# A change to a kernel

A Trainium2 kernel in raw Bass. Each change is traced through the code before it is run; then its result is given, and at the end why.

## The inputs

From the reference program:

~~~python
D_MODEL = 1024
BATCH = 1
SEQ = 512
DEPTH = 1
NSA_HEADS = 8
NSA_KV_HEADS = 2
HEAD_DIM = 64
NSA_WIDTH = NSA_HEADS * HEAD_DIM
KV_WIDTH = NSA_KV_HEADS * HEAD_DIM
POOL_WIDTH = D_MODEL - NSA_WIDTH
POOL_GROUPS = 4
POOL_GROUP_DIM = POOL_WIDTH // POOL_GROUPS
POOL_WINDOWS = (2, 4, 8, 16)
N_GATES = 3 * NSA_HEADS
IN_WIDTH = NSA_WIDTH + 6 * KV_WIDTH + N_GATES + POOL_WIDTH
CMP_BLOCK = 32
CMP_STRIDE = 16
CMP_HIDDEN = 256
SLC_BLOCK = 64
SLC_COUNT = 16
WINDOW = 512
Q_BLOCK = 128
NEG = -1e30
FORCE = 1e6
N_BUCKETS = 32
MAX_DISTANCE = 128
PEER_HEADS = 8
PEER_KEYS = 128
PEER_EXPERTS = PEER_KEYS * PEER_KEYS
PEER_QDIM = 256
PEER_TOPK = 16
TOKEN_CHUNK = 128
ALPHA = (2 * DEPTH) ** 0.25
BETA = (8 * DEPTH) ** -0.25
LN_EPS = 1e-5
kernel_name = "nsa_pool_peer_hybrid_deepnorm"
_drawn_inputs = setup_inputs
def setup_inputs(seed: int = 0) -> dict:
    key = jax.random.key(seed)
    ks = jax.random.split(key, 24)
    nrm = jax.random.normal
    L, D = DEPTH, D_MODEL
    f = CMP_BLOCK * HEAD_DIM
    return {
        "x": nrm(ks[0], (BATCH, SEQ, D), jnp.float32),
        "w_in": nrm(ks[1], (L, D, IN_WIDTH), jnp.float32) * D ** -0.5,
        "rel_table": nrm(ks[2], (N_BUCKETS, NSA_HEADS), jnp.float32) * 0.5,
        "cmp_pe_k": nrm(ks[3], (L, CMP_BLOCK, HEAD_DIM), jnp.float32) * 0.1,
        "cmp_pe_v": nrm(ks[4], (L, CMP_BLOCK, HEAD_DIM), jnp.float32) * 0.1,
        "cmp_k_w1": nrm(ks[5], (L, f, CMP_HIDDEN), jnp.float32) * f ** -0.5,
        "cmp_k_w2": nrm(ks[6], (L, CMP_HIDDEN, HEAD_DIM), jnp.float32) * CMP_HIDDEN ** -0.5,
        "cmp_v_w1": nrm(ks[7], (L, f, CMP_HIDDEN), jnp.float32) * f ** -0.5,
        "cmp_v_w2": nrm(ks[8], (L, CMP_HIDDEN, HEAD_DIM), jnp.float32) * CMP_HIDDEN ** -0.5,
        "pool_w": nrm(ks[9], (L, POOL_GROUPS, POOL_GROUP_DIM, POOL_GROUP_DIM), jnp.float32) * POOL_GROUP_DIM ** -0.5,
        "pool_scale": 1.0 + 0.02 * nrm(ks[10], (L, POOL_WIDTH), jnp.float32),
        "w_out": nrm(ks[11], (L, D, D), jnp.float32) * (D ** -0.5) * BETA,
        "ln1_g": 1.0 + 0.02 * nrm(ks[12], (L, D), jnp.float32),
        "ln1_b": 0.02 * nrm(ks[13], (L, D), jnp.float32),
        "peer_wq": nrm(ks[14], (L, D, PEER_HEADS * PEER_QDIM), jnp.float32) * D ** -0.5,
        "peer_subkeys": nrm(ks[15], (L, 2, PEER_KEYS, PEER_QDIM // 2), jnp.float32) * (PEER_QDIM // 2) ** -0.5,
        "peer_u": nrm(ks[16], (L, PEER_EXPERTS, D), jnp.float32) * D ** -0.5,
        "peer_v": nrm(ks[17], (L, PEER_EXPERTS, D), jnp.float32) * BETA,
        "ln2_g": 1.0 + 0.02 * nrm(ks[18], (L, D), jnp.float32),
        "ln2_b": 0.02 * nrm(ks[19], (L, D), jnp.float32),
    }
def setup_inputs(seed=0):
    import zlib
    import numpy as np
    out = dict(_drawn_inputs(seed))
    spreads = {}
    factors = {'cmp_pe_k': 16.272, 'pool_scale': 2.671, 'ln2_g': 8.469, 'ln2_b': 8.28}
    for name, (base, spread) in spreads.items():
        noise = np.random.default_rng([zlib.crc32(name.encode()), seed]).standard_normal(out[name].shape)
        drawn = base * np.exp(spread * noise) if base else spread * noise
        out[name] = __import__('jax').numpy.asarray(drawn.astype(out[name].dtype))
    for name, factor in factors.items():
        out[name] = (out[name] * factor).astype(out[name].dtype)
    return out
~~~

## The kernel

This version passes the check below. Parts that the changes do not touch are left out, as marked.

~~~python
from contextlib import ExitStack
import numpy as np
import concourse.bass as bass
from concourse import mybir
P = 128
T = 512
D = 1024
TT = T // P
KC = D // P
HEADS, GROUPS, DH = 8, 2, 64
PAIRS = HEADS // GROUPS
UNITS = GROUPS * TT
CMP_BLOCK, CMP_STRIDE, CMP_HIDDEN = 32, 16, 256
N_CMP = (T - CMP_BLOCK) // CMP_STRIDE + 1
# ... lines 15 to 19 left out
PEER_HEADS, SIDES, TOPK = 8, 2, 16
N_EXP = 128
ALPHA = 2 ** 0.25
LN_EPS = 1e-5
LOWEST, HIGHEST = -3.0e38, 3.0e38
ACT_SCALE = 16.0
W_SCALE = 128.0
GATE_SCALE = 256.0
# ... lines 28 to 33 stand in the diff
AX_X = mybir.AxisListType.X
PROJ = ["kc0", "kc1", "vc0", "vc1", "vslc", "vwin", "kslc", "kwin",
        "q0", "q1", "q2", "q3", "z0", "z1", "z2", "z3"]
N_PROJ = len(PROJ)
WOUT_CHUNKS = [4, 5, 6, 7, 0, 1, 2, 3]
FIRST_WOUT = N_PROJ
FIRST_WQ = FIRST_WOUT + KC
FIRST_U = FIRST_WQ + PEER_HEADS * SIDES
FIRST_V = FIRST_U + N_EXP
N_TILES = FIRST_V + N_EXP
# ... lines 44 to 49 stand in the diff
N_SEG = TT + 1
# ... lines 51 to 56 stand in the diff
GATE_CMP = 0
def n_cmp(i):
    return (i + 1) * P // CMP_STRIDE - 1
def layer(nc, x, xT, stream, w_gates, rel, rel_neg, onehot, w1, w2k, w2v, pe_kv, pool_w, pool_scale,
          inv_cnt, row_ok, ln1_g, ln1_b, subkeys, ln2_g, ln2_b, eye, iota_h, iota16, out,
          frev_d, act_d, w_d, res_d):
    ctx, front, first, attn, peer, stage_a, stage_b = (ExitStack() for _ in range(7))
    def sb(name, shape, dt=F32, scope=ctx):
        return scope.enter_context(nc.sbuf_tensor(name, shape, dt))
# ... lines 66 to 73 stand in the diff
    iota_t = sb("iota_t", [P, P], F16)
    iota16_t = sb("iota16_t", [P, TOPK])
    ln_stats = sb("ln_stats", [P, 2, 6])
# ... lines 77 to 125 left out
    c_hi = sb("c_hi", [P, KC, T], F16, front)
    c_lo = sb("c_lo", [P, KC, T], F16, front)
    lng = sb("lng", [P, D], F32, front)
    lnb = sb("lnb", [P, D], F32, front)
    res = sb("res", [P, TT, D], F32, front)
    front.close()
# ... lines 132 to 152 stand in the diff
    w_in_t = sb("w_in_t", [P, RAW, 2 * P], F32, stage_b)
    g_f = sb("g_f", [P, 2, T], F32, stage_b)
    g_hi = sb("g_hi", [P, 2, T], F16, stage_b)
    g_lo = sb("g_lo", [P, 2, T], F16, stage_b)
    lng2 = sb("lng2", [P, D], F32, stage_b)
    lnb2 = sb("lnb2", [P, D], F32, stage_b)
# ... lines 159 to 164 left out
    subk_t = wv[:, 5 * T:5 * T + 2 * P].rearrange("p (s k) -> p s k", s=2)
    top_v = wv[:, 6 * T:6 * T + TT * TOPK].rearrange("p (t k) -> p t k", t=TT)
# ... lines 167 to 172 stand in the diff
    x_hi_done, x_lo_done = sem("x_hi_done"), sem("x_lo_done")
    early_in, frev_ps, frev_sb, frev_out, bias_in = (
        sem(s) for s in ("early_in", "frev_ps", "frev_sb", "frev_out", "bias_in"))
    cmp_w_in, pe_in, consts_in, res_in = sem("cmp_w_in"), sem("pe_in"), sem("consts_in"), sem("res_in")
    zeroed = sem("zeroed")
    evac = sem("evac")
    gates_ps, gates_exp, gates_done = sem("gates_ps"), sem("gates_exp"), sem("gates_done")
    hid_ps, hid_b_done, hid_done = sem("hid_ps"), sem("hid_b_done"), sem("hid_done")
    kv_ps, kv_done = sem("kv_ps"), sem("kv_done")
    res_ready, y_done, pool_ps, pool_hi, pool_lo = (
        sem(s) for s in ("res_ready", "y_done", "pool_ps", "pool_hi", "pool_lo"))
    q_ready, bias_ready = sem("q_ready"), sem("bias_ready")
    s_done = sem("s_done")
    x_done = sem("x_done")
    e_done = sem("e_done")
    r_done = sem("r_done")
    t_done = sem("t_done")
    pt_act, pt_dve = sem("pt_act"), sem("pt_dve")
    pv_done = sem("pv_done")
    oT_hi, oT_free = sem("oT_hi"), sem("oT_free")
    mix_done = sem("mix_done")
    ln_var, ln_std, ln_norm, ln_out = sem("ln_var"), sem("ln_std"), sem("ln_norm"), sem("ln_out")
    hT_ps, hT_hi, hT_lo = sem("hT_ps"), sem("hT_hi"), sem("hT_lo")
    res_alpha, res_out, subk_in = sem("res_alpha"), sem("res_out"), sem("subk_in")
# ... lines 197 to 203 stand in the diff
    act_back = [sem(f"act_back{s}") for s in range(RAW)]
    g_done, g_hi_done, g_lo_done = sem("g_done"), sem("g_hi_done"), sem("g_lo_done")
    ln2_in, res_back, out_saved = sem("ln2_in"), sem("res_back"), sem("out_saved")
    block = ctx.enter_context(nc.Block())
    def num(b, i):
        return b + STEP * i
    def turn(b, i):
        return b // RAW + (STEP // RAW) * i + 1
# ... lines 212 to 214 left out
    def _(sp):
        def load_tile(b, i=0):
            sp.dma_start(raw[:, b % RAW], stream[num(b, i)]).then_inc(raw_in[b % RAW], 16)
        def next_tile(b, i=0):
            sp.wait_ge(lo_done, num(b, i) + 1)
            load_tile(b + RAW, i)
# ... lines 221 to 223 left out
        for c in range(4):
            sp.dma_start(xT_t[:, 2 * c:2 * c + 2], xT[:, 2 * c:2 * c + 2]).then_inc(x_in[c], 16)
            if c < RAW:
# ... lines 227 to 232 left out
        sp.dma_start(frev_d, frev[:].unsqueeze(1).to_broadcast([HEADS, P, FREV])).then_inc(frev_out, 16)
# ... lines 234 to 258 left out
        with sp.Fori(0, Q_LOOPS) as i:
            for k in range(STEP):
                next_tile(FIRST_WQ + Q_STRAIGHT + k, i)
        def save_act(m, i=0):
            sp.wait_ge(act_done, num(m, i) + 1)
            sp.dma_start(act_d[num(m, i)], act_out[:, m % RAW]).then_inc(act_saved[m % RAW], 16)
        def save_w(tt, st, quarter):
            i1 = (N_EXP // SEG_STEPS) * st + 8 * quarter
            sp.dma_start(w_d[:, bass.ds(i1, 8), tt * P:(tt + 1) * P],
                         w_buf[:, bass.ds(i1, 8), tt % 2, :]).then_inc(w_saved[tt], 16)
        def step(seg, st, m0=0):
            base = seg * SEG_TILES
            for k in range(STEP):
                next_tile(FIRST_U + base + k, st)
# ... lines 273 to 278 left out
        for seg in range(N_SEG):
            if seg == 0:
                step(0, 0)
                with sp.Fori(1, SEG_STEPS) as st:
# ... lines 283 to 289 stand in the diff
                for m in (seg * SEG_TILES + SEG, seg * SEG_TILES + SEG + 1):
                    next_tile(FIRST_U + m)
                    save_act(m - 1)
        save_act(N_EXP - 1)
        def load_g(m, i=0):
            s = m % RAW
            sp.dma_start(act_in[:, s], act_d[num(m, i)]).then_inc(act_back[s], 16)
            sp.dma_start(w_in_t[:, s], w_d[:, num(m, i)]).then_inc(act_back[s], 16)
        for s in range(2):
# ... lines 299 to 305 stand in the diff
        sp.dma_start(lnb2[:], ln2_b).then_inc(ln2_in, 16)
        def v_body(m, i=0):
            next_tile(FIRST_V + m, i)
            sp.wait_ge(g_done, num(m, i) + 1)
            load_g(m + RAW, i)
        with sp.Fori(0, V_LOOPS) as i:
            for k in range(STEP):
                v_body(k, i)
        for m in range(V_LOOPS * STEP, N_EXP - RAW):
            v_body(m)
        sp.wait_ge(g_done, N_EXP)
        sp.dma_start(res2, res_d.rearrange("(t p) d -> p t d", p=P)).then_inc(res_back, 16)
        for tt in range(TT):
            sp.wait_ge(ln_out, TT + tt + 1)
            sp.dma_start(out[tt * P:(tt + 1) * P, :], res2[:, tt]).then_inc(out_saved, 16)
        sp.wait_ge(out_saved, 16 * TT)
    @block.scalar
# ... lines 323 to 338 stand in the diff
            if name[:2] in ("kc", "vc"):
                kv, g = int(name[0] == "v"), int(name[2])
                two = ps[:].rearrange("p (t o) -> p t o", o=2)
                nc.scalar.activation(cmp_in[0:DH, kv, g, :], two[0:DH, :, 0], ACTF.Copy, scale=UNSCALE)
                done = nc.scalar.activation(cmp_in[DH:P, kv, g, :], two[DH:P, :, 1], ACTF.Copy,
                                            scale=UNSCALE)
            elif name[0] == "z":
                done = nc.scalar.activation(zp[:, int(name[1]), PAD:], ps[:], ACTF.Copy, scale=UNSCALE)
            elif name[0] == "q":
                done = nc.scalar.activation(qT[:, int(name[1]), :], ps[:], ACTF.Copy,
                                            scale=UNSCALE * DH ** -0.5)
            else:
                dst = {"kslc": kT_slc[:], "kwin": kT_win[:],
                       "vslc": v_slc[:].rearrange("p t d -> p (t d)"),
                       "vwin": v_win[:].rearrange("p t d -> p (t d)")}[name]
# ... lines 354 to 360 stand in the diff
                nc.scalar.activation(gates[:].rearrange("p t b h -> p t (b h)"),
                                     bank[4][:, 0:TT * 3 * HEADS].rearrange("p (t n) -> p t n", t=TT),
                                     ACTF.Exp, scale=-1.0).then_inc(gates_exp, 1)
                act.wait_ge(hid_b_done, 1)
                for kv in range(2):
                    for mh in range(2):
                        o = (2 * kv + mh) * 3 * N_CMP
                        done = nc.scalar.activation(
                            hid[:, kv, mh].rearrange("p g n -> p (g n)"), bank[2][:, o:o + 2 * N_CMP],
                            ACTF.Gelu, bias=hid_b[:, 2 * kv + mh:2 * kv + mh + 1])
                done.then_inc(hid_done, 1)
            if b == 10:
                act.wait_ge(kv_ps, 1)
                nc.scalar.copy(kT_cmp[0:DH, :], bank[3][0:DH, 0:N_CMP])
                nc.scalar.copy(kT_cmp[DH:P, :], bank[3][DH:P, N_CMP:2 * N_CMP])
                nc.scalar.copy(v_cmp[:].rearrange("n g d -> n (g d)"),
                               bank[3][0:N_CMP, 64:64 + GROUPS * DH]).then_inc(kv_done, 1)
        def exps(u, j):
# ... lines 379 to 382 left out
            if i == 0:
                for c in range(TT):
                    nc.scalar.activation(probs_c[:, c, 0:n_cmp(c)], neg_xc[:, c, 0:n_cmp(c)], ACTF.Exp,
                                         scale=-1.0, bias=neg_max_c[:, c:c + 1],
                                         accum_out=row_sum_c[:, c:c + 1])
            n = (i + 1) * P
            for br in (SLC, WIN):
                done = nc.scalar.activation(probs[:, par, br, 0:n], neg_x[:, par, br, 0:n], ACTF.Exp,
                                            scale=-1.0, bias=neg_max[:, par, br:br + 1],
                                            accum_out=row_sum[:, par, br:br + 1])
            done.then_inc(e_done, 1)
        def copy_pT(u, j):
# ... lines 395 to 398 left out
            nc.scalar.copy(probsT[:, par, SLC, 0:(i + 1) * P], bank[5][:, 0:(i + 1) * P])
            nc.scalar.copy(probsT[:, par, WIN, 0:(i + 1) * P],
                           bank[6][:, 0:(i + 1) * P]).then_inc(pt_act, 1)
        with act.Fori(0, PAIRS) as j:
# ... lines 403 to 408 left out
            nc.scalar.activation(c_hi[:, j, :], bank[7][:], ACTF.Copy, scale=ACT_SCALE).then_inc(oT_hi, 1)
        for g in range(POOL_GROUPS):
            act.wait_ge(pool_ps, g + 1)
# ... lines 412 to 418 stand in the diff
                                 bias=eps_t[:]).then_inc(ln_std, 1)
        for s in range(TT + 2):
            if s < TT:
                ln_sqrt(s, s)
            if s >= 2:
                tt = s - 2
                act.wait_ge(hT_ps, tt + 1)
                for half, ps in enumerate(banks_of(tt)):
                    done = nc.scalar.activation(
                        a_hi[:, 4 * half:4 * half + 4, tt * P:(tt + 1) * P],
                        ps[:].rearrange("p (c t) -> p c t", c=4), ACTF.Copy, scale=ACT_SCALE)
                done.then_inc(hT_hi, 1)
# ... lines 431 to 437 stand in the diff
            nc.scalar.activation(q_s[:, hs % 2], bank[b % 2][:], ACTF.Copy,
                                 scale=UNSCALE).then_inc(q_done, 1)
            if hs >= 1:
                copy_sim(hs - 1, i)
        def copy_sim(hs, i=0):
            act.wait_ge(sim_ps, num(hs, i) + 1)
            if hs >= 2:
                act.wait_ge(top_done, num(hs, i) - 1)
            nc.scalar.copy(sim[:, hs % 2].rearrange("p t k -> p (t k)"),
                           bank[5 + hs % 2][:]).then_inc(sim_sb, 1)
        for hs in range(Q_STRAIGHT):
            query(hs)
        with act.Fori(0, Q_LOOPS) as i:
            for k in range(STEP):
                query(Q_STRAIGHT + k, i)
        copy_sim(PEER_HEADS * SIDES - 1)
# ... lines 454 to 460 stand in the diff
            nc.scalar.activation(act_out[:, m % RAW], bank[b % 2][:], ACTF.Gelu,
# ... lines 462 to 478 stand in the diff
                with act.Fori(1, SEG_STEPS) as st:
                    step(0, st, True)
            else:
                if seg >= 3:
                    act.wait_ge(w_saved[seg - 3], 16 * 16)
# ... lines 484 to 492 stand in the diff
            nc.scalar.activation(g_hi[:, m % 2], g_f[:, m % 2], ACTF.Copy,
# ... lines 494 to 500 stand in the diff
                v_body(k, i)
        for m in range(V_LOOPS * STEP, N_EXP - 1):
            v_body(m)
        for tt in range(TT):
            ln_sqrt(tt, TT + tt)
    @block.vector
    def _(dve):
# ... lines 508 to 514 stand in the diff
                                                  op0=ALU.mult, op1=ALU.subtract)
        nc.vector.memset(eps_t[:], LN_EPS)
        for c in range(4):
# ... lines 518 to 530 stand in the diff
                dve.wait_ge(hid_ps, 1)
                ps = bank[2][:, 0:12 * N_CMP].rearrange("p (a g n) -> p a g n", a=4, g=3)
                nc.vector.tensor_copy(hid_b[:], ps[:, :, GROUPS, 0]).then_inc(hid_b_done, 1)
            if b == 9:
                gv = gates[:].rearrange("p t b h -> p (t b h)")
                dve.wait_ge(gates_exp, 1)
                nc.vector.tensor_scalar(gv, gv, 1.0, None, ALU.add)
# ... lines 538 to 540 left out
                nc.vector.tensor_scalar(gates[:, 0, GATE_CMP], gates[:, 0, GATE_CMP], row_ok_t[:], None, ALU.mult)
                dve.drain()
        def bias_max(u, j):
# ... lines 544 to 551 left out
            if i == 0:
                for c in range(TT):
                    c0 = T - (c + 1) * P + CMP_BLOCK - 1
                    nc.vector.tensor_tensor_reduce(
                        out=neg_xc[:, c, 0:n_cmp(c)], in0=bank[4][:, 32 * c:32 * c + n_cmp(c)],
                        in1=bias_cur[:, g, c0:c0 + CMP_STRIDE * (n_cmp(c) - 1) + 1:CMP_STRIDE],
                        scale=-1.0, scalar=HIGHEST, op0=ALU.add, op1=ALU.min,
# ... lines 559 to 565 left out
        def rescale(u, j):
# ... lines 567 to 586 left out
            for br in (SLC, WIN):
                done = nc.vector.tensor_scalar(probs[:, par, br, 0:n], probs[:, par, br, 0:n],
                                               row_scale[:, par, 1, br:br + 1], None, ALU.mult)
# ... lines 590 to 596 left out
        dve.sem_inc(oT_free, 1)
        with dve.Fori(0, PAIRS) as j:
# ... lines 599 to 607 left out
        for g in range(POOL_GROUPS):
            dve.wait_ge(pool_hi, g + 1)
# ... lines 610 to 616 stand in the diff
                h = slice(half * T, (half + 1) * T)
                nc.vector.scalar_tensor_tensor(out=r[:, tt, h], in0=ps[:], scalar=unscale, in1=r[:, tt, h],
                                               op0=ALU.mult, op1=ALU.add)
# ... lines 620 to 624 left out
        def ln_normal(r, tt, n):
# ... lines 626 to 628 left out
            nc.vector.tensor_scalar(r[:, tt], r[:, tt], ln_mv[:, tt, 0:1], ln_rstd[:, tt, 1:2],
                                    ALU.subtract, ALU.mult).then_inc(ln_norm, 1)
# ... lines 631 to 643 left out
        def top_keys(hs, i=0):
            s = sim[:, hs % 2]
            dve.wait_ge(sim_sb, num(hs, i) + 1)
# ... lines 647 to 661 left out
            head = hs // SIDES + (STEP // SIDES) * i
            for dst, src in ((picks_v, top_v), (picks_i, top_i)):
                done = nc.vector.tensor_copy(
                    dst[:, :, bass.ds(head, 1), hs % SIDES, :].rearrange("p t o k -> p t (o k)"), src)
# ... lines 666 to 672 stand in the diff
            query(hs)
        with dve.Fori(0, Q_LOOPS) as i:
            for k in range(STEP):
                query(Q_STRAIGHT + k, i)
        top_keys(PEER_HEADS * SIDES - 1)
        def best_pairs(tt, st, sub):
# ... lines 679 to 687 stand in the diff
            dve.drain()
            nc.vector.max(best_v[:, 8:16], r)
# ... lines 690 to 695 left out
        def expert_ids(tt, st, sub):
            h = bass.ds(2 * st + sub, 1)
# ... lines 698 to 700 left out
            sides = [P, SIDES * TOPK, TOPK]
            nc.vector.tensor_tensor(eq[:].rearrange("p s k a -> p (s k) a"),
                                    best_ab[:].rearrange("p s k -> p (s k)").unsqueeze(2).to_broadcast(sides),
# ... lines 704 to 730 stand in the diff
                if seg < TT and k in (0, 3):
                    best_pairs(seg, st, k // 3)
# ... lines 733 to 735 left out
        for seg in range(N_SEG):
            with dve.Fori(0, SEG_STEPS) as st:
# ... lines 738 to 744 stand in the diff
                nc.vector.reciprocal(gsum[:, 1], gsum[:, 0])
                dve.drain()
                nc.vector.scalar_tensor_tensor(
# ... lines 748 to 761 stand in the diff
            nc.vector.tensor_tensor(g_f[:, m % 2, 0:2 * P], act_in[:, s, 0:2 * P], w_in_t[:, s], ALU.mult)
            nc.vector.tensor_tensor(
                g_f[:, m % 2, 2 * P:].rearrange("p (b t) -> p b t", b=2),
                act_in[:, s, 2 * P:].rearrange("p (b t) -> p b t", b=2),
                w_buf[:, bass.ds(num(m, i), 1)].rearrange("p o b t -> p (o b) t"), ALU.mult).then_inc(g_done, 1)
        def g_low(m, i=0):
            dve.wait_ge(g_hi_done, num(m, i) + 1)
# ... lines 769 to 775 stand in the diff
        with dve.Fori(0, V_LOOPS) as i:
            for k in range(STEP):
                v_body(k, i)
        for m in range(V_LOOPS * STEP, N_EXP - 1):
            v_body(m)
        dve.wait_ge(res_back, 16)
        for tt in range(TT + 1):
# ... lines 783 to 787 left out
    def _(pool):
# ... lines 789 to 793 left out
        def copy_cur(g, j):
            rows = slice(g * DH, (g + 1) * DH)
            nc.gpsimd.tensor_copy(q_cur[rows, :], qT[rows, bass.ds(j, 1), :].rearrange("p o t -> p (o t)")
# ... lines 797 to 811 left out
        for g, window in enumerate(POOL_WINDOWS):
            src, shift, w = zp[:, g], 1, 0
            while shift < window:
                nc.gpsimd.tensor_tensor(win[:, w, PAD:], src[:, PAD:], src[:, PAD - shift:PAD + T - shift], ALU.add)
                pool.drain()
                src, w, shift = win[:, w], 1 - w, 2 * shift
            nc.gpsimd.tensor_tensor(win[:, w, PAD:], src[:, PAD:], inv_t[:, g], ALU.mult)
# ... lines 819 to 821 left out
        with pool.Fori(0, PAIRS - 1) as j:
# ... lines 823 to 828 left out
        for tt in range(TT):
            nc.gpsimd.tensor_scalar(res[:, tt], res[:, tt], ALPHA, 1.0, ALU.mult, ALU.mult)
            pool.drain()
        pool.sem_inc(res_ready, 1)
        def ln_affine(r, g, b, tt, n):
            pool.wait_ge(ln_norm, n + 1)
            nc.gpsimd.tensor_tensor(r[:, tt], r[:, tt], g[:], ALU.mult)
            pool.drain()
            nc.gpsimd.tensor_tensor(r[:, tt], r[:, tt], b[:], ALU.add)
# ... lines 838 to 843 stand in the diff
    @block.tensor
    def _(pe):
        mm = nc.tensor.matmul
        def three(ps, w_h, w_l, r_h, r_l, start, stop):
            mm(ps, w_h, r_h, start=start, stop=False)
# ... lines 849 to 855 stand in the diff
                    pe.wait_ge(x_lo_done, c // 2 + 1)
                cols = slice(c * P, (c + 1) * P)
                done = three(ps, w_hi[:, s, cols], w_lo[:, s, cols], a_hi[:, c], a_lo[:, c],
# ... lines 859 to 874 stand in the diff
                for lhs, rhs in ((l_hi, w_hi), (l_hi, w_lo), (l_lo, w_hi)):
                    for half in range(2):
                        done = mm(banks_of(tt)[half][:], lhs[:, toks], rhs[:, s, half * T:(half + 1) * T],
                                  start=start and rhs is w_hi and lhs is l_hi, stop=stop and lhs is l_lo)
# ... lines 879 to 882 left out
            else:
                done.then_inc(tile_used, 1)
        pe.wait_ge(early_in, 16 * 3)
        for half in range(2):
            done = mm(bank[5 + half][0:HEADS, 0:FREV // 2], rel_t[:],
# ... lines 888 to 926 left out
        def scores(u, j):
# ... lines 928 to 941 left out
            mm(bank[2 + par][:, 0:n], q, kT_win[rows, 0:n], start=True, stop=True).then_inc(s_done, 1)
# ... lines 943 to 956 left out
        def outputs(u, j):
            g, i, par = u // TT, u % TT, u % 2
            cols = slice(g * DH, (g + 1) * DH)
            ps = bank[7][cols, i * P:(i + 1) * P]
# ... lines 961 to 980 left out
        for g in range(POOL_GROUPS):
            pe.wait_ge(y_done, g + 1)
            mm(bank[g][:], pool_wt[:, g], zp[:, g, PAD:], start=True, stop=True).then_inc(pool_ps, 1)
# ... lines 984 to 988 left out
        pe.drain().then_inc(tile_used, 1)
        for tt in range(TT):
# ... lines 991 to 995 left out
        def similarities(hs, i=0):
            pe.wait_ge(q_done, num(hs, i) + 1)
            if hs >= 2:
                pe.wait_ge(sim_sb, num(hs, i) - 1)
            for tt in range(TT):
                toks = slice(tt * P, (tt + 1) * P)
                done = mm(bank[5 + hs % 2][:, toks], q_s[:, hs % 2, toks], subk_t[:, hs % SIDES],
                          start=True, stop=True)
            done.then_inc(sim_ps, 1)
        def query(hs, i=0):
            if hs >= 2:
                pe.wait_ge(q_done, num(hs, i) - 1)
            wT_times_aT(FIRST_WQ + hs, i)
            if hs >= 1:
                similarities(hs - 1, i)
        pe.wait_ge(hT_lo, TT)
        pe.wait_ge(subk_in, 16)
        for hs in range(Q_STRAIGHT):
            query(hs)
        with pe.Fori(0, Q_LOOPS) as i:
# ... lines 1016 to 1022 stand in the diff
            else:
                pe.wait_ge(q_done, PEER_HEADS * SIDES - 1 + m)
# ... lines 1025 to 1036 stand in the diff
                experts(seg * SEG_TILES + k, st, later)
                if seg >= 1:
                    for q in GROUPS_AT[k]:
                        retrieval(seg - 1, st, q)
        for seg in range(N_SEG):
            if seg == 0:
                step(0, 0)
                with pe.Fori(1, SEG_STEPS) as st:
                    step(0, st, True)
            else:
                with pe.Fori(0, SEG_STEPS) as st:
                    step(seg, st)
            if seg < N_SEG - 1:
                experts(seg * SEG_TILES + SEG)
                pe.wait_ge(pick_done, seg + 1)
                for row in range(3):
                    done = nc.tensor.transpose(bank[4][:, row * P:(row + 1) * P],
                                               pick3[:, row].rearrange("p h k -> p (h k)"), ident[:])
                done.then_inc(pickT_ps, 1)
                experts(seg * SEG_TILES + SEG + 1)
        pe.wait_ge(act_done, N_EXP)
        def v_tile(m, i=0, start=False, stop=False):
            pe.wait_ge(g_lo_done, num(m, i) + 1)
# ... lines 1060 to 1162 left out
~~~

## The check

Each version is built for the chip and then run in the instruction-level simulator with its race detector on. The run must end, and the outputs must be finite and agree with the reference within bounds. A version can fail by a data race, a semaphore race, a deadlock, NaN or inf, wrong values, a read of memory that it has not written, or a refusal by the build. The simulator fills memory that was never written with NaN and refuses most reads of bytes that still belong to an earlier tile. The race detector takes semaphore waits and drains, with what follows from them, as order. Queue order serves between TensorE's matmuls and transposes, except in the row-tile case below; on another engine it does not order a compute instruction's write after an earlier compute instruction's read, whatever the distance. It also counts as data races, when nothing orders them, two engines on one PSUM bank and 32-partition quadrant, reads included; two matmuls from different row tiles of one tiling mode into one bank and quadrant; and two Pool instructions in which different Q7 cores both read or both write the same 16 partitions, the cores being counted from each operand's start partition. A wait on an engine's compute instruction covers its earlier compute instructions. Most reads of SBUF or PSUM bytes last written under another tensor's name are refused, padding included.

## Change 1, to the kernel above

~~~diff
--- before.py
+++ after.py
@@ -28,6 +28,7 @@
 UNSCALE = 1.0 / (ACT_SCALE * W_SCALE)
 FREV = 640
 RAW = 3
+SPLIT = 3
 STEP = 6
 F32, F16, U32 = mybir.dt.float32, mybir.dt.float16, mybir.dt.uint32
 ALU, ACTF = mybir.AluOpType, mybir.ActivationFunctionType
@@ -44,6 +45,7 @@
 Q_STRAIGHT = (PEER_HEADS * SIDES) % STEP
 Q_LOOPS = (PEER_HEADS * SIDES) // STEP
 V_LOOPS = (N_EXP - RAW) // STEP
+AHEAD = SPLIT - 1
 SEG_STEPS = 4
 SEG = SEG_STEPS * STEP
 SEG_TILES = SEG + 2
@@ -51,6 +53,7 @@
 TOK_STEP = P // SEG_STEPS
 GROUP = 4
 STEP_GROUPS = TOK_STEP // GROUP
+RING = 4
 GROUPS_AT = [[0], [1], [2, 3], [4], [5], [6, 7]]
 assert SEG * N_SEG + 2 * TT == N_EXP
 SLC, WIN = range(2)
@@ -66,8 +69,8 @@
     def sem(name):
         return ctx.enter_context(nc.semaphore(name))
     raw = sb("raw", [P, RAW, D])
-    w_hi = sb("w_hi", [P, 2, D], F16)
-    w_lo = sb("w_lo", [P, 2, D], F16)
+    w_hi = sb("w_hi", [P, SPLIT, D], F16)
+    w_lo = sb("w_lo", [P, SPLIT, D], F16)
     a_hi = sb("a_hi", [P, KC, T], F16)
     a_lo = sb("a_lo", [P, KC, T], F16)
     ident = sb("ident", [P, P])
@@ -132,21 +135,21 @@
     w_buf = sb("w_buf", [P, N_EXP, 2, P], F32, peer)
     picks_v = sb("picks_v", [P, TT, PEER_HEADS, SIDES, TOPK], F32, stage_a)
     picks_i = sb("picks_i", [P, TT, PEER_HEADS, SIDES, TOPK], F32, stage_a)
-    cand = sb("cand", [P, TOPK, TOPK], F32, stage_a)
-    cand_r = sb("cand_r", [P, TOPK, TOPK], F32, stage_a)
     best_v = sb("best_v", [P, TOPK], F32, stage_a)
     best_i = sb("best_i", [P, TOPK], U32, stage_a)
     best_ab = sb("best_ab", [P, SIDES, TOPK], U32, stage_a)
     eq = sb("eq", [P, SIDES, TOPK, TOPK], F32, stage_a)
-    eq_i = sb("eq_i", [P, SIDES, TOPK, TOPK], F32, stage_a)
+    cand, cand_r = eq[:, 0], eq[:, 1]
     score = sb("score", [P, PEER_HEADS, TOPK], F32, stage_a)
     gsum = sb("gsum", [P, 2, PEER_HEADS], F32, stage_a)
     pick3 = sb("pick3", [P, 3, PEER_HEADS, TOPK], F32, stage_a)
     pickT = sb("pickT", [P, 4, P], F32, stage_a)
     gate_h = sb("gate_h", [P, P], F16, stage_a)
-    pick_cur = sb("pick_cur", [P, 4, TOK_STEP], F32, stage_a)
-    oh2 = sb("oh2", [P, 2, GROUP, P], F16, stage_a)
-    oh1 = sb("oh1", [P, 2, GROUP, 2, P], F16, stage_a)
+    pick_cur = sb("pick_cur", [P, 2, TOK_STEP], F32, stage_a)
+    gate_cur = sb("gate_cur", [P, TOK_STEP], F32, stage_a)
+    oh2 = sb("oh2", [P, RING, GROUP, P], F16, stage_a)
+    eq1 = sb("eq1", [P, RING, GROUP, P], F16, stage_a)
+    oh1 = sb("oh1", [P, RING, 2, GROUP, P], F16, stage_a)
     act_out = sb("act_out", [P, RAW, T], F32, stage_a)
     stage_a.close()
     act_in = sb("act_in", [P, RAW, T], F32, stage_b)
@@ -167,6 +170,7 @@
     top_i = wv[:, 6 * T + P:6 * T + P + TT * TOPK].bitcast(U32).rearrange("p (t k) -> p t k", t=TT)
     res2 = wv[:, 0:TT * D].rearrange("p (t d) -> p t d", t=TT)
     bank = [ctx.enter_context(nc.psum_tensor(f"bank{i}", [P, 512], F32)) for i in range(8)]
+    w_bank = [bank[i] for i in (2, 3, 5, 6)]
     raw_in = [sem(f"raw_in{s}") for s in range(RAW)]
     hi_done, lo_done, tile_used = sem("hi_done"), sem("lo_done"), sem("tile_used")
     x_in = [sem(f"x_in{c}") for c in range(4)]
@@ -197,7 +201,8 @@
     q_done, sim_ps, sim_sb, top_done = sem("q_done"), sem("sim_ps"), sem("sim_sb"), sem("top_done")
     score_done, exp_done, pick_done, pickT_ps, pickT_free = (
         sem(s) for s in ("score_done", "exp_done", "pick_done", "pickT_ps", "pickT_free"))
-    oh_done, wbank_done, wbank_free = (sem(s) for s in ("oh_done", "wbank_done", "wbank_free"))
+    eq_done, oh_hi_done, oh_lo_done, pickT_done, wbank_done, wbank_free = (
+        sem(s) for s in ("eq_done", "oh_hi_done", "oh_lo_done", "pickT_done", "wbank_done", "wbank_free"))
     w_saved = [sem(f"w_saved{s}") for s in range(2)]
     act_done = sem("act_done")
     act_saved = [sem(f"act_saved{s}") for s in range(RAW)]
@@ -283,7 +288,7 @@
                     step(0, st, 1)
             else:
                 if seg in (2, 3):
-                    sp.wait_ge(wbank_free, 2 + (seg - 1) * (P // GROUP))
+                    sp.wait_ge(wbank_free, RING + (seg - 1) * (P // GROUP))
                 with sp.Fori(0, SEG_STEPS) as st:
                     step(seg, st)
             if seg < N_SEG - 1:
@@ -299,7 +304,7 @@
             sp.wait_ge(w_saved[s], 16 * 16)
         for s in range(RAW):
             sp.wait_ge(act_saved[s], 16 * ((N_EXP - s + RAW - 1) // RAW))
-        sp.wait_ge(wbank_free, 2 + T // GROUP)
+        sp.wait_ge(wbank_free, RING + T // GROUP)
         for m in range(RAW):
             load_g(m)
         sp.dma_start(lng2[:], ln2_g).then_inc(ln2_in, 16)
@@ -323,16 +328,16 @@
     def _(act):
         def hi(b, i=0):
             act.wait_ge(raw_in[b % RAW], 16 * turn(b, i))
-            if b >= 2:
-                act.wait_ge(tile_used, num(b, i) - 1)
-            nc.scalar.activation(w_hi[:, b % 2], raw[:, b % RAW], ACTF.Copy,
+            if b >= SPLIT:
+                act.wait_ge(tile_used, num(b, i) - SPLIT + 1)
+            nc.scalar.activation(w_hi[:, b % SPLIT], raw[:, b % RAW], ACTF.Copy,
                                  scale=W_SCALE).then_inc(hi_done, 1)
         for c in range(4):
             act.wait_ge(x_in[c], 16)
             nc.scalar.activation(a_hi[:, 2 * c:2 * c + 2], xT_t[:, 2 * c:2 * c + 2], ACTF.Copy,
                                  scale=ACT_SCALE).then_inc(x_hi_done, 1)
-            if c == 0:
-                hi(0)
+            if c < AHEAD:
+                hi(c)
         def copy_out(b):
             name, ps = PROJ[b], bank[b % 2]
             act.wait_ge(tile_used, b + 1)
@@ -354,7 +359,7 @@
                 done = nc.scalar.activation(dst, ps[:], ACTF.Copy, scale=UNSCALE)
             done.then_inc(evac, 1)
         for b in range(N_PROJ):
-            hi(b + 1)
+            hi(b + AHEAD)
             copy_out(b)
             if b == 8:
                 act.wait_ge(gates_ps, 1)
@@ -412,7 +417,7 @@
             nc.scalar.activation(c_hi[:, PAIRS + g, :], bank[g][:], ACTF.Copy,
                                  scale=pool_sc16[:, g:g + 1]).then_inc(pool_hi, 1)
         for b in range(FIRST_WOUT, FIRST_WQ):
-            hi(b + 1)
+            hi(b + AHEAD)
         def ln_sqrt(tt, n):
             act.wait_ge(ln_var, n + 1)
             nc.scalar.activation(ln_rstd[:, tt, 0:1], ln_mv[:, tt, 1:2], ACTF.Sqrt,
@@ -431,7 +436,7 @@
                 nc.scalar.mul(res[:, tt], res[:, tt], ALPHA).then_inc(res_alpha, 1)
         def query(hs, i=0):
             b = FIRST_WQ + hs
-            hi(b + 1, i)
+            hi(b + AHEAD, i)
             act.wait_ge(tile_used, num(b, i) + 1)
             if hs >= 2:
                 act.wait_ge(sim_ps, num(hs, i) - 1)
@@ -454,7 +459,6 @@
         act.wait_ge(res_out, 16)
         def gelu(m, i=0, later=False):
             b = FIRST_U + m
-            hi(b + 1, i)
             act.wait_ge(tile_used, num(b, i) + 1)
             if m >= RAW or later:
                 act.wait_ge(act_saved[m % RAW], 16 * (turn(m, i) - 1))
@@ -462,17 +466,32 @@
                                  scale=UNSCALE).then_inc(act_done, 1)
         def copy_w(tt, st, q):
             n = tt * (P // GROUP) + STEP_GROUPS * st + q
-            act.wait_ge(wbank_done, n + 3)
+            act.wait_ge(wbank_done, n + RING + 1)
             nc.scalar.activation(w_buf[:, :, tt % 2, bass.ds(TOK_STEP * st + GROUP * q, GROUP)],
-                                 bank[2 + q % 2][:].rearrange("p (t i) -> p i t", t=GROUP), ACTF.Copy,
+                                 w_bank[q % RING][:].rearrange("p (t i) -> p i t", t=GROUP), ACTF.Copy,
                                  scale=1.0 / GATE_SCALE).then_inc(wbank_free, 1)
+        def gate_high(tt, st, q):
+            act.wait_ge(eq_done, tt * (P // GROUP) + STEP_GROUPS * st + q + 1)
+            for t in range(GROUP):
+                c = GROUP * q + t
+                done = nc.scalar.activation(oh1[:, q % RING, 0, t], eq1[:, q % RING, t], ACTF.Copy,
+                                            scale=gate_cur[:, c:c + 1])
+            done.then_inc(oh_hi_done, 1)
         def step(seg, st, later=False):
             for k in range(STEP):
+                hi(FIRST_U + seg * SEG_TILES + k + AHEAD, st)
+                if seg >= 1:
+                    if k == 0:
+                        act.wait_ge(pickT_done, seg)
+                        nc.scalar.copy(gate_cur[:], pickT[:, 2, bass.ds(TOK_STEP * st, TOK_STEP)])
+                        act.drain()
+                    for q in GROUPS_AT[k]:
+                        gate_high(seg - 1, st, q)
                 gelu(seg * SEG_TILES + k, st, later)
                 if seg >= 1:
                     for q in GROUPS_AT[k]:
                         copy_w(seg - 1, st, q)
-        act.sem_inc(wbank_free, 2)
+        act.sem_inc(wbank_free, RING)
         for seg in range(N_SEG):
             if seg == 0:
                 step(0, 0)
@@ -484,9 +503,11 @@
                 with act.Fori(0, SEG_STEPS) as st:
                     step(seg, st)
             if seg < N_SEG - 1:
-                gelu(seg * SEG_TILES + SEG)
+                hi(FIRST_U + seg * SEG_TILES + SEG + AHEAD)
                 act.wait_ge(score_done, seg + 1)
                 nc.scalar.activation(score[:], score[:], ACTF.Exp).then_inc(exp_done, 1)
+                gelu(seg * SEG_TILES + SEG)
+                hi(FIRST_U + seg * SEG_TILES + SEG + 1 + AHEAD)
                 gelu(seg * SEG_TILES + SEG + 1)
         def g_high(m, i=0):
             act.wait_ge(g_done, num(m, i) + 1)
@@ -494,7 +515,8 @@
                                  scale=ACT_SCALE).then_inc(g_hi_done, 1)
         g_high(0)
         def v_body(m, i=0):
-            hi(FIRST_V + m + 1, i)
+            if m + AHEAD < N_EXP:
+                hi(FIRST_V + m + AHEAD, i)
             g_high(m + 1, i)
         with act.Fori(0, V_LOOPS) as i:
             for k in range(STEP):
@@ -508,7 +530,7 @@
         def lo(b, i=0):
             dve.wait_ge(hi_done, num(b, i) + 1)
             nc.vector.scalar_tensor_tensor(
-                out=w_lo[:, b % 2], in0=raw[:, b % RAW], scalar=W_SCALE, in1=w_hi[:, b % 2],
+                out=w_lo[:, b % SPLIT], in0=raw[:, b % RAW], scalar=W_SCALE, in1=w_hi[:, b % SPLIT],
                 op0=ALU.mult, op1=ALU.subtract).then_inc(lo_done, 1)
         def low_of(dst, src, high, scale=ACT_SCALE):
             return nc.vector.scalar_tensor_tensor(out=dst, in0=src, scalar=scale, in1=high,
@@ -518,13 +540,14 @@
             dve.wait_ge(x_hi_done, c + 1)
             low_of(a_lo[:, 2 * c:2 * c + 2], xT_t[:, 2 * c:2 * c + 2],
                    a_hi[:, 2 * c:2 * c + 2]).then_inc(x_lo_done, 1)
+            if c < AHEAD:
+                lo(c)
             if c == 0:
-                lo(0)
                 dve.wait_ge(frev_ps, 1)
                 nc.vector.tensor_copy(frev[:, 0:FREV // 2], bank[5][0:HEADS, 0:FREV // 2])
                 nc.vector.tensor_copy(frev[:, FREV // 2:], bank[6][0:HEADS, 0:FREV // 2]).then_inc(frev_sb, 1)
         for b in range(N_PROJ):
-            lo(b + 1)
+            lo(b + AHEAD)
             if b == 7:
                 dve.wait_ge(consts_in, 16 * 8)
                 nc.vector.tensor_scalar(pool_sc16[:], pool_sc[:], ACT_SCALE, None, ALU.mult)
@@ -610,7 +633,7 @@
             low_of(c_lo[:, PAIRS + g, :], bank[g][:], c_hi[:, PAIRS + g, :],
                    pool_sc16[:, g:g + 1]).then_inc(pool_lo, 1)
         for b in range(FIRST_WOUT, FIRST_WQ):
-            lo(b + 1)
+            lo(b + AHEAD)
         def ln_moments(r, tt, n, unscale):
             dve.wait_ge(mix_done, n + 1)
             for half, ps in enumerate(banks_of(tt)):
@@ -666,7 +689,7 @@
             done.then_inc(top_done, 1)
             dve.drain()
         def query(hs, i=0):
-            lo(FIRST_WQ + hs + 1, i)
+            lo(FIRST_WQ + hs + AHEAD, i)
             if hs >= 1:
                 top_keys(hs - 1, i)
         for hs in range(Q_STRAIGHT):
@@ -679,9 +702,9 @@
             h = bass.ds(2 * st + sub, 1)
             a = picks_v[:, tt, h, 0, :].rearrange("p o k -> p (o k)").unsqueeze(2).to_broadcast([P, TOPK, TOPK])
             b = picks_v[:, tt, h, 1, :].to_broadcast([P, TOPK, TOPK])
-            nc.vector.tensor_tensor(cand[:], a, b, ALU.add)
-            dve.drain()
-            c, r = (t[:].rearrange("p a b -> p (a b)") for t in (cand, cand_r))
+            nc.vector.tensor_tensor(cand, a, b, ALU.add)
+            dve.drain()
+            c, r = (t.rearrange("p a b -> p (a b)") for t in (cand, cand_r))
             nc.vector.max(best_v[:, 0:8], c)
             dve.drain()
             nc.vector.match_replace(r, in_to_replace=best_v[:, 0:8], in_values=c, imm_value=LOWEST)
@@ -704,27 +727,26 @@
                                     iota16_t[:].unsqueeze(1).to_broadcast(sides), ALU.is_equal)
             dve.drain()
             ids = picks_i[:, tt, h].rearrange("p o s k -> p (o s) k").unsqueeze(2)
-            nc.vector.tensor_tensor(eq_i[:], eq[:], ids.to_broadcast([P, SIDES, TOPK, TOPK]), ALU.mult)
-            dve.drain()
-            nc.vector.tensor_reduce(pick3[:, 0:2, h, :].rearrange("p s o k -> p s (o k)"), eq_i[:],
+            nc.vector.tensor_tensor(eq[:], eq[:], ids.to_broadcast([P, SIDES, TOPK, TOPK]), ALU.mult)
+            dve.drain()
+            nc.vector.tensor_reduce(pick3[:, 0:2, h, :].rearrange("p s o k -> p s (o k)"), eq[:],
                                     AX_X, ALU.add)
+            dve.drain()
         def one_hots(tt, st, q):
-            n = tt * (P // GROUP) + STEP_GROUPS * st + q
-            dve.wait_ge(wbank_done, n + 1)
+            dve.wait_ge(wbank_done, tt * (P // GROUP) + STEP_GROUPS * st + q + 1)
             for t in range(GROUP):
-                c = slice(GROUP * q + t, GROUP * q + t + 1)
-                i1, i2, g_all, g_rest = (pick_cur[:, row, c] for row in range(4))
-                nc.vector.tensor_scalar(oh2[:, q % 2, t], iota_t[:], i2, None, ALU.is_equal)
-                nc.vector.tensor_scalar(oh1[:, q % 2, t, 0], iota_t[:], i1, g_all, ALU.is_equal, ALU.mult)
-                done = nc.vector.tensor_scalar(oh1[:, q % 2, t, 1], iota_t[:], i1, g_rest,
-                                               ALU.is_equal, ALU.mult)
-            done.then_inc(oh_done, 1)
+                c = GROUP * q + t
+                nc.vector.tensor_scalar(eq1[:, q % RING, t], iota_t[:], pick_cur[:, 0, c:c + 1], None,
+                                        ALU.is_equal)
+                done = nc.vector.tensor_scalar(oh2[:, q % RING, t], iota_t[:], pick_cur[:, 1, c:c + 1], None,
+                                               ALU.is_equal)
+            done.then_inc(eq_done, 1)
         def step(seg, st):
             for k in range(STEP):
-                lo(FIRST_U + seg * SEG_TILES + k + 1, st)
+                lo(FIRST_U + seg * SEG_TILES + k + AHEAD, st)
                 if seg >= 1:
                     if k == 0:
-                        nc.vector.tensor_copy(pick_cur[:], pickT[:, :, bass.ds(TOK_STEP * st, TOK_STEP)])
+                        nc.vector.tensor_copy(pick_cur[:], pickT[:, 0:2, bass.ds(TOK_STEP * st, TOK_STEP)])
                         dve.drain()
                     for q in GROUPS_AT[k]:
                         one_hots(seg - 1, st, q)
@@ -738,7 +760,7 @@
                 step(seg, st)
             if seg < N_SEG - 1:
                 dve.drain().then_inc(score_done, 1)
-                lo(FIRST_U + seg * SEG_TILES + SEG + 1)
+                lo(FIRST_U + seg * SEG_TILES + SEG + AHEAD)
                 dve.wait_ge(exp_done, seg + 1)
                 nc.vector.tensor_reduce(gsum[:, 0], score[:], AX_X, ALU.add)
                 dve.drain()
@@ -748,14 +770,14 @@
                     out=pick3[:, 2], in0=score[:], scalar=GATE_SCALE,
                     in1=gsum[:, 1].unsqueeze(2).to_broadcast([P, PEER_HEADS, TOPK]),
                     op0=ALU.mult, op1=ALU.mult).then_inc(pick_done, 1)
-                lo(FIRST_U + seg * SEG_TILES + SEG + 2)
+                lo(FIRST_U + seg * SEG_TILES + SEG + 1 + AHEAD)
                 dve.wait_ge(pickT_ps, seg + 1)
                 nc.vector.tensor_copy(pickT[:, 0:3].rearrange("p r t -> p (r t)"), bank[4][:, 0:3 * P])
                 dve.drain()
                 nc.vector.tensor_copy(gate_h[:], pickT[:, 2])
                 dve.drain()
                 nc.vector.tensor_tensor(pickT[:, 3], pickT[:, 2], gate_h[:], ALU.subtract)
-                dve.drain()
+                dve.drain().then_inc(pickT_done, 1)
         def g_product(m, i=0):
             s = m % RAW
             dve.wait_ge(act_back[s], 32 * turn(m, i))
@@ -769,7 +791,8 @@
             low_of(g_lo[:, m % 2], g_f[:, m % 2], g_hi[:, m % 2]).then_inc(g_lo_done, 1)
         def v_body(m, i=0):
             g_product(m + 1, i)
-            lo(FIRST_V + m + 1, i)
+            if m + AHEAD < N_EXP:
+                lo(FIRST_V + m + AHEAD, i)
             g_low(m + 1, i)
         g_product(0)
         g_low(0)
@@ -838,6 +861,17 @@
             pool.drain().then_inc(ln_out, 1)
         for tt in range(TT):
             ln_affine(res, lng, lnb, tt, tt)
+        def gate_low(tt, st, q):
+            pool.wait_ge(eq_done, tt * (P // GROUP) + STEP_GROUPS * st + q + 1)
+            rest = pickT[:, 3, bass.ds(TOK_STEP * st + GROUP * q, GROUP)]
+            nc.gpsimd.tensor_tensor(oh1[:, q % RING, 1], eq1[:, q % RING],
+                                    rest.unsqueeze(2).to_broadcast([P, GROUP, P]), ALU.mult)
+            pool.drain().then_inc(oh_lo_done, 1)
+        for tt in range(TT):
+            pool.wait_ge(pickT_done, tt + 1)
+            with pool.Fori(0, SEG_STEPS) as st:
+                for q in range(STEP_GROUPS):
+                    gate_low(tt, st, q)
         pool.wait_ge(ln2_in, 32)
         for tt in range(TT):
             ln_affine(res2, lng2, lnb2, tt, TT + tt)
@@ -849,7 +883,7 @@
             mm(ps, w_h, r_l, start=False, stop=False)
             return mm(ps, w_l, r_h, start=False, stop=stop)
         def wT_times_aT(b, i=0, x_waits=False):
-            s, ps = b % 2, bank[b % 2][:]
+            s, ps = b % SPLIT, bank[b % 2][:]
             pe.wait_ge(lo_done, num(b, i) + 1)
             for c in range(KC):
                 if x_waits and c % 2 == 0:
@@ -859,16 +893,16 @@
                              c == 0, c == KC - 1)
             done.then_inc(tile_used, 1)
         def a_times_w(b):
-            s = b % 2
+            s = b % SPLIT
             pe.wait_ge(lo_done, b + 1)
             for tt in range(TT):
                 for c in range(KC):
                     cols, toks = slice(c * P, (c + 1) * P), slice(tt * P, (tt + 1) * P)
-                    done = three(bank[s][:, toks], a_hi[:, c, toks], a_lo[:, c, toks],
+                    done = three(bank[b % 2][:, toks], a_hi[:, c, toks], a_lo[:, c, toks],
                                  w_hi[:, s, cols], w_lo[:, s, cols], c == 0, c == KC - 1)
             done.then_inc(tile_used, 1)
         def rows_times_tile(b, i, l_hi, l_lo, start, stop, done_sem=None):
-            s = b % 2
+            s = b % SPLIT
             pe.wait_ge(lo_done, num(b, i) + 1)
             for tt in range(TT):
                 toks = slice(tt * P, (tt + 1) * P)
@@ -1016,7 +1050,7 @@
             for k in range(STEP):
                 query(Q_STRAIGHT + k, i)
         similarities(PEER_HEADS * SIDES - 1)
-        pe.sem_inc(wbank_done, 2)
+        pe.sem_inc(wbank_done, RING)
         def experts(m, i=0, later=False):
             if m >= 2 or later:
                 pe.wait_ge(act_done, num(m, i) - 1)
@@ -1025,12 +1059,13 @@
             wT_times_aT(FIRST_U + m, i)
         def retrieval(tt, st, q):
             n = tt * (P // GROUP) + STEP_GROUPS * st + q
-            pe.wait_ge(oh_done, n + 1)
+            pe.wait_ge(oh_hi_done, n + 1)
+            pe.wait_ge(oh_lo_done, n + 1)
             pe.wait_ge(wbank_free, n + 1)
             for t in range(GROUP):
-                ps = bank[2 + q % 2][:, t * P:(t + 1) * P]
-                mm(ps, oh2[:, q % 2, t], oh1[:, q % 2, t, 0], start=True, stop=False)
-                done = mm(ps, oh2[:, q % 2, t], oh1[:, q % 2, t, 1], start=False, stop=True)
+                ps = w_bank[q % RING][:, t * P:(t + 1) * P]
+                mm(ps, oh2[:, q % RING, t], oh1[:, q % RING, 0, t], start=True, stop=False)
+                done = mm(ps, oh2[:, q % RING, t], oh1[:, q % RING, 1, t], start=False, stop=True)
             done.then_inc(wbank_done, 1)
         def step(seg, st, later=False):
             for k in range(STEP):
~~~

### Trace

**Step 1. Hunks in order.**
- Constants: SPLIT = 3, AHEAD = 2, RING = 4.
- `w_hi`, `w_lo`: 2 slots become 3, 2048 B per partition more each.
- stage_a: `cand`, `cand_r` become views of `eq`; `eq_i` goes. `pick_cur` shrinks. `gate_cur`, `eq1` are new. `oh2`, `oh1` get 4 slots.
- `w_bank` = banks 2, 3, 5, 6.
- `oh_done` is replaced by `eq_done`, `oh_hi_done`, `oh_lo_done`, `pickT_done`.
- SP: `wbank_free` thresholds use RING.
- ACT: `hi` runs two tiles ahead on slot b % 3; `gate_high` is new; `hi` moves out of `gelu`; in V, `hi` is guarded by `m + AHEAD < N_EXP`.
- DVE: `lo` runs two ahead, guarded alike in V; `eq` is used in place; `one_hots` writes `eq1` and `oh2`; `pickT_done` is incremented.
- Pool: `gate_low`.
- PE: slots b % SPLIT, two one-hot waits, `w_bank`, initial `wbank_done` of 4.

**Step 2. Split ring, first to last trip.** `hi(b)` waits `tile_used, num(b, i) - SPLIT + 1`. For b = 3 that is 1, so tile 0, the last user of slot 0, is finished. STEP = 6 is a multiple of 3, so b % 3 holds across Fori trips. Indices: projections start with hi(0) and hi(1), then hi(2) to hi(17); W_out gives 18 to 25; queries 26 to 41; seg 0 runs 42 to 65, its tail 66 and 67; seg 1 starts at 40 + 26 + 2 = 68; seg 4 ends at 40 + 127 + 2 = 169 = FIRST_V + 1; V starts at 170. No tile is repeated or skipped. In V, `hi` stops at m = 125, tile FIRST_V + 127 = 295, the last one. Each call `hi(b + 2)` waits for `tile_used` = b, the very value that `hi(b + 1)` waited for at the same place before.

**Step 3. Raw loads.** Is tile b + 2 in `raw` in time? Tile b + 2 is loaded by `next_tile(b - 1)` after `lo(b - 1)`, an earlier call on DVE. The expert tail prints `next_tile(FIRST_U + m)` before `save_act(m - 1)`, so `next_tile` of m - 1 stands behind at most gelu(m - 3), which precedes `hi` of m + 2 on ACT. No cycle appears in the printed lines; the other SP lines are left out.

**Step 4. Retrieval ring.** Group n = 4: DVE waits `wbank_done` 5 = 4 initial + retrieval 0. Retrieval 0 waited `oh_hi_done` 1 and `oh_lo_done` 1, so the old readers of `eq1[0]`, `oh2[0]` and `oh1[0]` are done. ACT and Pool inherit this through `eq_done`. PE waits `wbank_free` 5 = 4 + copy_w 0 before reusing bank 2. Eight groups per step keep q % 4 aligned. For a cycle: q = 2 at k = 2 needs the previous step's retrieval 6, at its k = 5, which is earlier on every queue. The last group, n = 127, gives 4 + 128 = RING + T // GROUP for SP.

**Step 5. gate_cur, pick_cur, pickT.** `gate_cur` is rewritten on ACT after earlier reads by `gate_high` on ACT; queue order is no cover. `copy_w` of q = 7 waited `wbank_done` n + 5, so retrieval n ended, and that waited for `gate_high` n. It closes. `pick_cur` is rewritten after `lo`, which waits on a `hi` issued behind that same `copy_w`. `pickT` is rewritten after `pickT_ps`; PE transposes behind all retrievals of the previous tile, so the ACT and Pool readers are finished.

**Step 6. eq views.** Can `cand` overwrite `eq` while the reduce still reads it? The new `dve.drain()` at the end of `expert_ids` answers that. `match_replace` goes from eq[:, 0] to eq[:, 1], disjoint. Some lines of `best_pairs` are left out. `gate_low`'s operands are SBUF only and start at partition 0. Banks 5 and 6 were last read by `copy_sim`; PE's act_done waits for gelu, behind it on ACT, cover that.

**Step 7. Space.** Growth is 4096 B for the split ring, plus 2048 (`oh2`), 4096 (`eq1`), 4096 (`oh1`), 128 (`gate_cur`), minus 256 and 4096: 10,112 B. Printed tensors live with `w_buf` (131,072) and stage_a (37,824) reach about 210,700 B of the about 208 KiB that the Trainium skill's SBUF page calls usable on trn2. Lines 77 to 125 are left out, so the total cannot be formed.

**Step 8. V phase: who protects `g_hi` and `g_lo`?** Both have two slots, m % 2. ACT's body is a guarded `hi(FIRST_V + m + AHEAD, i)`, then `g_high(m + 1, i)`. `g_high` itself waits only `g_done, num(m, i) + 1`. The old reader of slot (m + 1) % 2 is PE's V tile m - 1, so something must tell ACT that this tile ended. At m = 1, `hi(FIRST_V + 3)` waits `tile_used` FIRST_V + 1: tile 0 finished, then g_high(2) overwrites slot 0. At m = 60 likewise tile 59 is finished before g_high(61). At m = 125, `hi(FIRST_V + 127)` waits FIRST_V + 125: tile 124 finished, then g_high(126) overwrites slot 0.

At m = 126 the loop `range(V_LOOPS * STEP, N_EXP - 1)` still calls v_body, but 126 + 2 = 128 fails the guard. No `tile_used` wait is made. g_high(127) overwrites `g_hi[:, 1]`, which tile 125 read.

**Step 9. Any other order with tile 125?** g_high(127) waits for g_product(127), which waits only `act_back`. SP issued load_g(127) after `lo_done` for FIRST_V + 124 and `g_done` 125; neither comes from PE. DVE's earlier lo(FIRST_V + 127) depends on `tile_used` FIRST_V + 125, tile 124 only. g_low(126) depends on g_hi_done 127, no further. So neither ACT nor DVE has learned that tile 125 ended. DVE's g_low(127) likewise writes `g_lo[:, 1]` with only `g_hi_done` 128 behind it. Before the change, `hi(FIRST_V + 127)` stood in v_body(126) and waited FIRST_V + 126, which was this order. The `v_tile` operand lines are left out, but a two-slot `g_hi` with g_lo_done per tile leaves slot m % 2 as what it reads.

DVE's `g_f[:, 1]`, rewritten by g_product(127) after g_low(125) read it, is safe: g_low(126) waited g_high(126), which waited g_product(126), issued behind g_low(125).

**Step 10. Weighing.** The retrieval pipeline and the three-slot split ring close. The guard added at the V tail removes the wait that also protected the two-slot g buffers, on every schedule: the writes of `g_hi[:, 1]` and `g_lo[:, 1]` for tile 127 are unordered with the matmuls of tile 125. A space refusal is possible but not shown. The forecast is a data race in the last V tiles.

Verdict before the run: it fails with a data race (chance of passing: 6 in 100).

### Result

The version failed with a data race.

~~~text
RaceCondition: Single-core race (core 0)
WRITE(g_hi) without proper synchronization with prior op READ(g_hi) which is PE instruction #8900, but this WRITE is only synchronized with PE instructions through #8896.
Prior Instruction I-8771 :  PE Matmult out=[dt.float32@bank1_set:[[512, 128], [1, 512]]] in=[dt.float16@w_lo_set+2560:[[3072, 128], [1, 512]], dt.float16@g_hi_set+512:[[1024, 128], [1, 128]]] start_tensor_calc=False stop_tensor_calc=False tile_size=(128, 128) tile_position=(0, 0) 
Current Instruction I-2658 : ACT Activation wait:S[g_done]>=128 out=[dt.float16@g_hi_set+512:[[1024, 128], [1, 512]]] in=[dt.float32@g_f_set+512:[[1024, 128], [1, 512]], 0, 16, 0] func=ActivationFunctionType.Copy  update:S[g_hi_done]++1
~~~

## Trying a fix

Steps 8 and 9 found this. The reader is tile 125: `w_lo` offset 2560 is slot 2 = 293 % 3, half 1. The writer, waiting `g_done` 128, is g_high(127). The repair has ACT's v_body(126) wait for `tile_used` FIRST_V + 126, covering g_low(127) through `g_hi_done` 128.

~~~diff
--- before.py
+++ after.py
@@ -518,4 +518,6 @@
             if m + AHEAD < N_EXP:
                 hi(FIRST_V + m + AHEAD, i)
+            else:
+                act.wait_ge(tile_used, FIRST_V + m)
             g_high(m + 1, i)
         with act.Fori(0, V_LOOPS) as i:
~~~

At m = 126 the new wait asks for 168 + 126 = 294, the value that the kernel before the change also waited for there. Tile 125 needs only g_low(125) and lo(FIRST_V + 125), both issued before it, so no cycle arises. ACT's write, and behind it DVE's write of `g_lo[:, 1]`, then follow tile 125. No space is added. A second fault in the last tile or the closing layer norm is the remaining risk, and it looks small. Chance of passing: 91 in 100.

The patched version passed the check.

The run confirms that one ACT wait at m = 126 orders the last reuse of both g buffers in the simulator; the patched version was not run on a chip. It cures the fault. It gives up only ACT running past tile 125 there, which two slots rule out anyway, and keeps the change whole. A `tile_used` wait inside `g_high` would be another place to mend.

## Why change 1 failed

The rule, from the check's text, is that between two engines only semaphore waits, drains and what follows from them give order. Before the change, the `tile_used` wait in the `hi` call of `v_body` gave it, in front of each `g_high` that reuses a slot.

A run on the chip can go wrong: the Trainium skill's architecture page says engines run in parallel and unsynchronized access to the same memory is a real hazard, so tile 125 could be multiplied with tile 127's values (not run).

The trace in hindsight. The trace's forecast was right. Step 8 decided it, running m = 126 through the guard, and step 9 excluded every other order. Steps 8 and 9 hold. Recounted: the tile ranges 42 to 65 and 170, `tile_used` values for m = 1, 60, 125 and 126, the growth of 10,112 B, stage_a at 37,824 B and the printed total near 210,700 B.

The failing run settles the space doubt of step 7, since that version was built and ran. Step 3 rested partly on left-out SP lines, step 6 on left-out lines of `best_pairs`, and step 8 on left-out operands of `v_tile`, which the message shows to include `g_hi`. The second fault named, on `g_lo[:, 1]`, is gone from the patched version too, and the pass shows no further fault behind the first.

To carry over. When a change deepens a prefetch and guards its last calls, list the other buffers that were ordered only by the waits inside those calls, and run the final iterations, where the guard skips the wait, against each buffer whose slots are reused there.
